# A change to a kernel

A Trainium2 kernel in Tile for eight cores. Each change is traced through the code before it is run; then its result is given, and at the end why.

## The inputs

From the reference program:

~~~python
D_MODEL = 1024
BATCH = 1
SEQ = 1024
DEPTH = 1
CHUNK = 64
EPS = 1e-6
DN_HEADS = 4
DN_DK = 128
DN_DV = 128
DN_QK_W = DN_HEADS * DN_DK
DN_V_W = DN_HEADS * DN_DV
DN_QKV_W = 2 * DN_QK_W + DN_V_W
CONV_WIDTH = 4
SWA_Q_HEADS = 8
SWA_KV_HEADS = 2
SWA_HEAD_DIM = 64
SWA_Q_W = SWA_Q_HEADS * SWA_HEAD_DIM
SWA_KV_W = SWA_KV_HEADS * SWA_HEAD_DIM
SWA_WINDOW = 128
SWA_WINDOW_CHUNKS = SWA_WINDOW // CHUNK
PEER_HEADS = 8
PEER_N_KEYS = 128
PEER_N_EXPERTS = PEER_N_KEYS * PEER_N_KEYS
PEER_D_KEY = 256
PEER_D_HALF = PEER_D_KEY // 2
PEER_TOPK = 16
PEER_TOKEN_BLOCK = 128
IN_SIZES = (DN_QKV_W, DN_HEADS, DN_HEADS, DN_V_W, SWA_Q_W, SWA_KV_W, SWA_KV_W, D_MODEL, D_MODEL)
IN_WIDTH = sum(IN_SIZES)
kernel_name = 'hybrid_deltanet_swa_peer_block'
_drawn_inputs = setup_float32
def setup_float32(seed: int = 0) -> dict:
    key = jax.random.key(0)
    ks = jax.random.split(key, 24)
    f32 = jnp.float32
    L = DEPTH
    D = D_MODEL
    def nrm(k, shape, scale):
        return jax.random.normal(k, shape, f32) * scale
    dt = jnp.exp(jax.random.uniform(ks[8], (L, DN_HEADS), f32, math.log(1e-3), math.log(1e-1)))
    return {
        'x': nrm(ks[0], (BATCH, SEQ, D), 1.0),
        'c': nrm(ks[1], (BATCH, D), 1.0),
        'ada_w': nrm(ks[2], (L, D, 6 * D), 0.5 * D ** -0.5),
        'ada_b': nrm(ks[3], (L, 6 * D), 0.02),
        'norm1_gain': 1.0 + nrm(ks[4], (L, D), 0.02),
        'w_in': nrm(ks[5], (L, D, IN_WIDTH), D ** -0.5),
        'conv_w': nrm(ks[6], (L, DN_QKV_W, CONV_WIDTH), CONV_WIDTH ** -0.5),
        'dn_a_log': jnp.log(jax.random.uniform(ks[7], (L, DN_HEADS), f32, 1.0, 16.0)),
        'dn_dt_bias': dt + jnp.log(-jnp.expm1(-dt)),
        'dn_out_gain': 1.0 + nrm(ks[9], (L, DN_DV), 0.02),
        'swa_sinks': nrm(ks[10], (L, SWA_Q_HEADS), 1.0),
        'w_dn_up': nrm(ks[11], (L, DN_V_W, D), DN_V_W ** -0.5),
        'w_swa_up': nrm(ks[12], (L, SWA_Q_W, D), SWA_Q_W ** -0.5),
        'w_out': nrm(ks[13], (L, D, D), D ** -0.5),
        'norm2_gain': 1.0 + nrm(ks[14], (L, D), 0.02),
        'peer_w_q': nrm(ks[15], (L, D, PEER_HEADS * PEER_D_KEY), D ** -0.5),
        'peer_sub_keys': nrm(ks[16], (L, PEER_HEADS, 2, PEER_N_KEYS, PEER_D_HALF), PEER_D_HALF ** -0.5),
        'peer_u': nrm(ks[17], (L, PEER_N_EXPERTS, D), D ** -0.5),
        'peer_v': nrm(ks[18], (L, PEER_N_EXPERTS, D), PEER_HEADS ** -0.5),
        'final_gain': 1.0 + nrm(ks[19], (D,), 0.02),
    }
def setup_float32(seed=0):
    import zlib
    import numpy as np
    out = dict(_drawn_inputs(seed))
    spreads = {}
    factors = {'ada_b': 3.793,
     'norm1_gain': 8.0,
     'dn_out_gain': 8.0,
     'swa_sinks': 8.0,
     'norm2_gain': 51.134,
     'final_gain': 7.845}
    for name, (base, spread) in spreads.items():
        noise = np.random.default_rng([zlib.crc32(name.encode()), seed]).standard_normal(out[name].shape)
        drawn = base * np.exp(spread * noise) if base else spread * noise
        out[name] = __import__('jax').numpy.asarray(drawn.astype(out[name].dtype))
    for name, factor in factors.items():
        out[name] = (out[name] * factor).astype(out[name].dtype)
    return out
def setup_inputs():
    return {k: jnp.asarray(v).astype(jnp.bfloat16) for k, v in setup_float32(0).items()}
~~~

## The kernel

This version passes the check below. Parts that the changes do not touch are left out, as marked.

~~~python
from contextlib import ExitStack
import ml_dtypes
import numpy as np
import concourse.bass as bass
from concourse import mybir
F32, BF, F16 = mybir.dt.float32, mybir.dt.bfloat16, mybir.dt.float16
I32, U32, U16 = mybir.dt.int32, mybir.dt.uint32, mybir.dt.uint16
ACT = mybir.ActivationFunctionType
ALU = mybir.AluOpType
AX = mybir.AxisListType.X
GROUPS = [list(range(8))]
ALL8 = ("core_a", "core_b", "hbm")
EPS = 1e-6
def input_shard_spec():
    return {
        "ada_w": (None, None, ALL8),
        "ada_b": (None, ALL8),
        "peer_u": (None, ALL8, None),
        "peer_v": (None, ALL8, None),
    }
def _consts():
    p = np.arange(128)[:, None]
# ... lines 23 to 43 left out
def kernel(tc, ins, outs):
# ... lines 45 to 51 left out
    V = nc.vector
    G = nc.gpsimd
    with ExitStack() as top:
        cp = top.enter_context(tc.tile_pool(name="cp", bufs=1))
        psp = top.enter_context(tc.tile_pool(name="psp", bufs=8, space=bass.MemoryType.PSUM))
        def bank(shape, dt=F32):
            n = int(np.prod(shape[1:]))
            t = psp.tile([128, 2048 // mybir.dt.size(dt)], dt, tag="bank", name="bank")
            ap = t[:, 0:n]
            if len(shape) == 3:
                ap = ap.rearrange("p (a b) -> p a b", a=shape[1])
            return ap
        ar = top.enter_context(tc.tile_pool(name="ar", bufs=1))
        ARENA = 187
        def A(off, shape, dt, name):
            size = int(np.prod(shape[1:])) * mybir.dt.size(dt)
            assert off * 1024 + size <= ARENA * 1024, name
            return ar.tile(shape, dt, name=name, offset=int(off * 1024))
        def bump(start, end):
            cur = [start * 1024]
            def alloc(shape, dt, name):
                size = int(np.prod(shape[1:])) * mybir.dt.size(dt)
                o = cur[0]
                cur[0] += (size + 31) // 32 * 32
                assert cur[0] <= end * 1024, (name, cur[0] / 1024)
                return ar.tile(shape, dt, name=name, offset=o)
            return alloc
        act_copy = nc.scalar.copy
        dve_copy = V.tensor_copy
        ET = mybir.EngineType
        top.enter_context(tc.manual_schedule(engines={ET.PE, ET.DVE, ET.Activation, ET.SP}))
        a_idp, a_blob, a_fl = _consts()
        idp = cp.tile([128, 256], BF, name="idp")
        blob = cp.tile([128, 1664], BF, name="blob")
        vec = cp.tile([24, 128], BF, name="vec")
        vec2 = cp.tile([14, 128], BF, name="vec2")
        flg = cp.tile([128, 2], F32, name="flg")
# ... lines 89 to 99 left out
        QH = bump(80, 112)
# ... lines 101 to 104 left out
        def xload(i):
            nc.sync.dma_start(xh[:, 1 + 2 * i:3 + 2 * i, :], xin[bass.ds(half * 512 + 256 * i, 256), :].rearrange("(a p) d -> p a d", p=128))
        nc.sync.dma_start(idp[:], nc.inline_tensor(a_idp, "idp_t")[:, :])
        adw = ins["ada_w"][0].rearrange("(k p) c -> p k c", p=128)
        def adaload(i):
            nc.sync.dma_start(ada[:, 2 * i:2 * i + 2, :], adw[:, 2 * i:2 * i + 2, :])
# ... lines 111 to 120 left out
        def wqkv_load(ct, k0=0, k1=8):
            nc.sync.dma_start(wqkv[:, k0:k1, ct * 128:(ct + 1) * 128], win[:, k0:k1, bass.ds(ct * 512 + head * 128, 128)])
        mhalf = cp.tile([128, 8], F32, name="mhalf")
        G.memset(mhalf[:], -0.5)
        onesbf = cp.tile([128, 128], BF, name="onesbf")
        G.memset(onesbf[:], 1.0)
        epst = cp.tile([128, 2], F32, name="epst")
        G.memset(epst[:, 0:1], EPS)
        G.memset(epst[:, 1:2], -0.5 * float(np.log(128.0)))
        cw = cp.tile([128, 3, 4], BF, name="cw")
        adt = cp.tile([128, 8], BF, name="adt")
        snk = cp.tile([128, 8], BF, name="snk")
        gdn128 = cp.tile([128, 128], BF, name="gdn128")
        gate_t = cp.tile([128, 16], F16, name="gate_t")
        wqkv_load(1)
        def loads_before_mod():
            wqkv_load(0)
            nc.sync.dma_start(cw[:], ins["conv_w"][0].rearrange("(a r) j -> r a j", a=3)[bass.ds(head * 128, 128), :, :])
            nc.sync.dma_start(wab[:], win[:, :, 1536:1544])
            nc.sync.dma_start(flg[:], nc.inline_tensor(a_fl, "flg_t")[bass.ds(pid, 1), :, :].rearrange("o p f -> p (o f)"))
        def loads_after_mod():
            nc.sync.dma_start(adt[:, 0:4], ins["dn_a_log"][0, :].partition_broadcast(128))
            nc.sync.dma_start(adt[:, 4:8], ins["dn_dt_bias"][0, :].partition_broadcast(128))
            wqkv_load(2)
            nc.sync.dma_start(blob[:], nc.inline_tensor(a_blob, "blob_t")[:, :])
            nc.sync.dma_start(snk[:], ins["swa_sinks"][0, :].partition_broadcast(128))
            nc.sync.dma_start(gdn128[:], ins["dn_out_gain"][0, :].partition_broadcast(128))
        def w_cols(c0, n):
            return (8, n), win[:, :, c0:c0 + n]
# ... lines 150 to 164 left out
        W = {}
        def wload(*names):
            for name in names:
                off, ((a, b), src) = jobs[name]
                W[name] = A(off, [128, a, b], BF, name)
                nc.sync.dma_start(W[name][:], src)
        DL = bump(112, 151)
        xown = DL([128, 1024], BF, "xown")
        xoT = cp.tile([128, 8, 128], BF, name="xoT")
        ptb = [bank([128, 2, 512], F16) for _ in range(4)]
        pth = bank([128, 8, 64], F16)
        ssq = cp.tile([128, 5], F32, name="ssq")
        rs = cp.tile([128, 5], F32, name="rs")
# ... lines 178 to 181 left out
        def norm_stat(i):
            n = 64 if i == 0 else 128
            xi = xh[0:n, i, :]
            if i in (2, 4):
                V.scalar_tensor_tensor(junk2[:], xi, 1.0, xi, ALU.mult, ALU.mult, accum_out=ssq[:, i:i + 1])
            else:
                act(junk[0:n, :], xi, ACT.Square, accum_out=ssq[0:n, i:i + 1])
        def norm_rs(i, w=1):
            n, c = 64 if i == 0 else 128, slice(i, i + w)
            V.tensor_scalar(ssq[0:n, c], ssq[0:n, c], 1.0 / 1024, EPS, ALU.mult, ALU.add)
            G.tensor_tensor(rs[0:n, c], ssq[0:n, c], mhalf[0:n, 0:w], ALU.pow)
        def norm_scale(i, xn):
            n = 64 if i == 0 else 128
            V.tensor_scalar(xn[0:n, :], xh[0:n, i, :], rs[0:n, i:i + 1], None, ALU.mult)
        def norm_post(i, xn):
            for k in range(8):
                if i == 0:
                    nc.tensor.transpose(pth[:, k, :], xn[0:64, k * 128:(k + 1) * 128], id16[0:64, 0:64])
                else:
                    nc.tensor.transpose(ptb[k // 2][:, k % 2, (i - 1) * 128:i * 128], xn[:, k * 128:(k + 1) * 128], id16)
        vT = cp.tile([128, 38], F32, name="vT")
        sc = cp.tile([128, 8], F16, name="sc")
        pvec = bank([128, 38], BF)
        pwarm = bank([128, 512])
        def warm(n):
            for _ in range(n):
                mm(pwarm[:, 0:256], id_bf, idp[:], start=True, stop=True)
# ... lines 209 to 212 left out
        def mod_mm(k0, k1):
            for k in range(k0, k1):
                for i in range(6):
                    mm(pmod[:, i:i + 1], ada[:, k, i * 128:(i + 1) * 128], sc[:, k:k + 1], start=k == 0 and i == 0, stop=k == 7 and i == 5)
        mod_mm(0, 4)
        warm(14)
# ... lines 219 to 225 left out
        norm_rs(3, 2)
        dve_copy(vT[:], pvec)
        norm_post(1, xns[1])
        norm_post(2, xns[0])
# ... lines 230 to 232 left out
        modo = cp.tile([128, 6], F32, name="modo")
        V.tensor_tensor(modo[:], pmod, vT[:, 24:30], ALU.add)
        modr = cp.tile([128, 8, 6], F32, name="modr")
        def exchange(dst, src, pat, **kw):
            with tc.collective(replica_groups=GROUPS, shared_outs=[dst], sems=1) as cc:
                (recv,) = cc.sems
                inc = cc.remote_dma_broadcast_einops(dst, src, remote_sem=recv, **{kw["kind"]: pat})
                cc.wait_inc(recv, inc, acquire=[dst])
        def allgather(dst, src, pat):
            exchange(dst, src, pat, kind="repeat")
        def alltoall(dst, src, pat):
            exchange(dst, src, pat, kind="rearrange")
# ... lines 245 to 259 left out
        gs1 = cp.tile([128, 8], F32, name="gs1")
        V.scalar_tensor_tensor(gs1[:], mod[:, 8:16], 1.0, vT[:, 8:16], ALU.add, ALU.mult)
        for k in range(8):
            o, i = hT[:, k, 64:576], ptb[k // 2][:, k % 2, :]
            if k in (2, 3, 6):
                act(o, i, ACT.Identity, bias=mod[:, k:k + 1], scale=gs1[:, k:k + 1])
            else:
                V.tensor_scalar(o, i, gs1[:, k:k + 1], mod[:, k:k + 1], ALU.mult, ALU.add)
        norm_scale(0, xns[0])
        wload("sq", "skv")
        nc.sync.dma_start(xown[:], xin[bass.ds(pid * 128, 128), :])
        wload("g0", "g1", "z", "g2")
        htmp = A(44, [128, 8, 64], F32, "htmp")
        gs2 = cp.tile([128, 8], F32, name="gs2")
        def halo():
            norm_post(0, xns[0])
            V.tensor_tensor(htmp[:], pth, gs1[:].unsqueeze(2).to_broadcast([128, 8, 64]), ALU.mult)
            V.tensor_tensor(hT[:, :, 0:64], htmp[:], mod[:, 0:8].unsqueeze(2).to_broadcast([128, 8, 64]), ALU.add)
            V.scalar_tensor_tensor(gs2[:], mod[:, 32:40], 1.0, vT[:, 16:24], ALU.add, ALU.mult)
            G.tensor_copy(hO[:], hT[:, :, bass.ds(head * 128, 192)])
        OW = bump(151, 183)
# ... lines 281 to 288 left out
        MG = bump(154, 166)
# ... lines 290 to 296 left out
        UT = A(0, [128, 16, 8, 128], BF, "UT")
# ... lines 298 to 300 left out
        nmx = cp.tile([128, 8], F32, name="nmx")
        den = cp.tile([128, 8], F32, name="den")
        snf = cp.tile([128, 8], F32, name="snf")
        ngm = cp.tile([128, 8], F32, name="ngm")
        es = cp.tile([128, 8], F32, name="es")
        held, issued = [], [False]
        def freed(name):
            if issued[0]:
                wload(name)
            else:
                held.append(name)
        def gate(name, dst):
            w = W[name]
            p = bank([128, 512])
            for k in range(8):
                mm(p, hO[:, k, 64:192], w[:, k, :], start=k == 0, stop=k == 7)
                if k % 2 and k < 7:
                    yield
            act(dst, p, ACT.Tanh, scale=0.5)
            if name == "z":
                V.scalar_tensor_tensor(dst, dst, 1.0, p, ALU.add, ALU.mult)
                G.tensor_scalar(dst, dst, 0.5, None, ALU.mult)
                G.tensor_tensor(gz[:], dst.rearrange("p (a b) -> p a b", a=4), gdn128[:].unsqueeze(1).to_broadcast([128, 4, 128]), ALU.mult)
            else:
                G.tensor_scalar(dst, dst, 0.5, 0.5, ALU.mult, ALU.add)
            yield
        def fillers():
            w = W["sq"]
            psq = bank([128, 4, 128])
            for i in range(4):
                for k in range(8):
                    mm(psq[:, i, :], w[:, k, i * 128:(i + 1) * 128], hO[:, k, 64:192], start=k == 0, stop=k == 7)
                if i == 1:
                    yield
            act_copy(sqT[:], psq)
            wload("g3")
            yield
            w = W["skv"]
# ... lines 339 to 341 left out
            for kv in range(2):
                act_copy(skT[0:64, 0, kv, :], psk[kv * 64:kv * 64 + 64, :])
                dve_copy(skT[64:128, 1, kv, :], psk[kv * 64:kv * 64 + 64, :])
            yield
            psv = bank([128, 2, 128])
            for k in range(8):
                mm(psv[:, 0, :], hO[:, k, 0:128], w[:, k, 128:256], start=k == 0, stop=k == 7)
            for k in range(8):
                mm(psv[0:64, 1, :], hO[:, k, 128:192], w[:, k, 128:256], start=k == 0, stop=k == 7)
            act_copy(sv[:, 0, :], psv[:, 0, :])
            dve_copy(sv[0:64, 1, :], psv[0:64, 1, :])
            wload("wsu")
            yield
            yield from gate("g0", sgd[:, 0:512])
            yield from gate("g1", sgd[:, 512:1024])
            V.tensor_tensor(es[:], ngm[:], snf[:], ALU.subtract)
            act(es[:], es[:], ACT.Exp)
            V.tensor_tensor(den[:], den[:], es[:], ALU.add)
            V.reciprocal(den[:], den[:])
            for hb in range(2):
                pt0 = bank([128, 4, 128], F16)
                pt1 = bank([128, 4, 128], F16)
                for h in range(4):
                    nc.tensor.transpose(pt0[:, h, :], pr[:, hb * 4 + h, 0:128], id16)
                for h in range(4):
                    nc.tensor.transpose(pt1[0:64, h, :], pr[:, hb * 4 + h, 128:192], id16)
                act_copy(prT[:, hb * 4:hb * 4 + 4, 0, :], pt0)
                dve_copy(prT[0:64, hb * 4:hb * 4 + 4, 1, :], pt1[0:64])
                yield
            p = bank([128, 8, 128], BF)
            for k in range(8):
                nc.tensor.transpose(p[:, k, :], xown[:, k * 128:(k + 1) * 128], id_bf)
            dve_copy(xoT[:], p)
            yield
            pos = bank([128, 8, 64])
            for h in range(8):
                kv = slice((h // 4) * 64, (h // 4 + 1) * 64)
                mm(pos[:, h, :], prT[:, h, 0, :], sv[:, 0, kv], start=True, stop=False)
                mm(pos[:, h, :], prT[:, h, 1, :], sv[:, 1, kv], start=False, stop=True)
            V.tensor_tensor(osw[:], pos, den[:].unsqueeze(2).to_broadcast([128, 8, 64]), ALU.mult)
            yield
            yield from gate("g2", sgs[:, 0:512])
            pt = bank([128, 4, 128], F16)
            oswf = osw[:].rearrange("p a b -> p (a b)")
            for j in range(4):
                nc.tensor.transpose(pt[:, j, :], oswf[:, j * 128:(j + 1) * 128], id16)
            act_copy(oswT[:], pt)
            yield
        def s_fillers():
            for i in range(4):
                pb = bank([128, 2, 192])
                for j in range(2):
                    mm(pb[:, j, :], sqT[:, i, :], skT[:, j, i // 2, :], start=True, stop=False)
                    mm(pb[:, j, :], id_bf, smask[:], start=False, stop=True)
                V.tensor_reduce(nmx[:, 2 * i:2 * i + 2], pb, AX, ALU.max)
                V.scalar_tensor_tensor(ngm[:, 2 * i:2 * i + 2], nmx[:, 2 * i:2 * i + 2], -0.125, snf[:, 2 * i:2 * i + 2], ALU.mult, ALU.min)
                yield
                for j in range(2):
                    h = 2 * i + j
                    act(pr[:, h, :], pb[:, j, :], ACT.Exp, bias=ngm[:, h:h + 1], scale=0.125, accum_out=den[:, h:h + 1])
            yield
        def u_fillers():
            for i in range(4):
                un = W[f"u{i}"]
                for j in range(8):
                    p = bank([128, 4, 128], BF)
                    for k in range(4):
                        kk = (j % 2) * 4 + k
                        nc.tensor.transpose(p[:, k, :], un[:, j // 2, kk * 128:(kk + 1) * 128], id_bf)
                    UEVAC(UT[:, 4 * i + j // 2, (j % 2) * 4:(j % 2) * 4 + 4, :], p)
                    if j == 7 and i == 0:
                        freed("wq2")
                    yield
        nue = [0]
        def UEVAC(o, i):
            nue[0] += 1
            (act_copy if nue[0] % 3 == 0 or nue[0] > 10 else dve_copy)(o, i)
        def fill_sk():
            sk = W["sk"]
            ps = [bank([128, 8, 128], BF) for _ in range(2)]
            for n in range(2):
                for j in range(8):
                    nc.tensor.transpose(ps[n][:, j, :], sk[:, n * 8 + j, :], id_bf)
            def ev():
                for n in range(2):
                    dve_copy(sbT[:, n * 8:(n + 1) * 8, :], ps[n])
            return ev
        gens = {"f": fillers(), "u": u_fillers(), "s": s_fillers(), "z": gate("z", zth[:])}
        def fill(n=1, g="f"):
            for _ in range(n):
                next(gens[g], None)
        yT, pre, pcs = {}, {}, {}
        phalo = bank([128, 3, 4])
        nT = {}
        pps = {}
        def proj_mm(ct, n0=0, n1=8):
            if n0 == 0:
                pps[ct] = bank([128, 512])
            for n in range(n0, n1):
                k = (0, 2, 1, 3, 4, 5, 6, 7)[n]
                mm(pps[ct], wqkv[:, k, ct * 128:(ct + 1) * 128], hT[:, k, 64:576], start=n == 0, stop=n == 7)
        def proj_ev(ct):
            pre[ct] = QH([128, 516], F16, f"pre{ct}")
            dve_copy(pre[ct][:, 3:515], pps[ct])
        def proj_halo(cts):
            for ct in cts:
                for k in range(8):
                    mm(phalo[:, ct, 0:3], wqkv[:, k, ct * 128:(ct + 1) * 128], hT[:, k, 61:64], start=k == 0, stop=k == 7)
        def halo_ev(ct):
            V.tensor_scalar(pre[ct][:, 0:3], phalo[:, ct, 0:3], flg[:, 0:1], None, ALU.mult)
        def conv(ct):
            pc = bank([128, 512])
            for j in range(4):
                mm(pc, diag[:, ct * 4 + j, :], pre[ct][:, j:j + 512], start=j == 0, stop=j == 3)
            y = QH([128, 512], F16, f"yT{ct}")
            yT[ct] = y
            if ct == 2:
                vth = DL([128, 512], F32, "vth")
                act(vth[:], pc, ACT.Tanh, scale=0.5)
                V.scalar_tensor_tensor(y[:], vth[:], 1.0, pc, ALU.add, ALU.mult)
                return
            act(y[:], pc, ACT.Silu)
            if ct < 2:
                sq = QH([128, 512], BF, f"sq{ct}")
                V.tensor_tensor(sq[:], y[:], y[:], ALU.mult)
                pcs[ct] = sq
        lrs = {}
        def l2n_ln(ct):
            pq = bank([128, 512])
            mm(pq, onesbf[:], pcs[ct][:], start=True, stop=True)
            lrs[ct] = QH([128, 512], F32, f"lr{ct}")
            act(lrs[ct][:], pq, ACT.Ln, bias=epst[:, 0:1])
        def l2n_exp(ct):
            lr = lrs[ct]
            if ct == 0:
                act(lr[:], lr[:], ACT.Exp, scale=-0.5, bias=epst[:, 1:2])
            else:
                act(lr[:], lr[:], ACT.Exp, scale=-0.5)
            if ct == 1:
                l2n_mul(1)
        def l2n_mul(ct):
            n = DL([128, 512], F16, f"nT{ct}")
            V.tensor_tensor(n[:], yT[ct][:], lrs[ct][:], ALU.mult)
            nT[ct] = n
        proj_mm(1)
        proj_ev(1)
        halo()
        proj_mm(0)
        proj_ev(0)
        proj_halo((1, 0))
# ... lines 492 to 497 left out
        abs_ = cp.tile([128, 4, 8], F32, name="abs_")
        dve_copy(abs_[:], pab)
        av = cp.tile([128, 4], F32, name="av")
        bv = cp.tile([128, 4], F32, name="bv")
        hd = cp.tile([128, 2], F32, name="hd")
        dve_copy(av[:].unsqueeze(2), abs_[:, :, bass.ds(head, 1)])
        dve_copy(bv[:].unsqueeze(2), abs_[:, :, bass.ds(head + 4, 1)])
        dve_copy(hd[:, 0:1], adt[:, bass.ds(head, 1)])
        dve_copy(hd[:, 1:2], adt[:, bass.ds(head + 4, 1)])
        beta = cp.tile([128, 4], F32, name="beta")
        nbeta = cp.tile([128, 4], F32, name="nbeta")
# ... lines 509 to 511 left out
        sp1 = cp.tile([128, 4], F32, name="sp1")
        sp2 = cp.tile([128, 4], F32, name="sp2")
        ld = cp.tile([128, 4], F32, name="ld")
# ... lines 515 to 524 left out
        ea = cp.tile([128, 1], F32, name="ea")
# ... lines 526 to 537 left out
        gg = cp.tile([128, 16], F32, name="gg")
        V.tensor_scalar(gg[:, 0:4], pg[:, 0:4], -1.0, None, ALU.mult)
        V.tensor_tensor(gg[:, 4:8], pg[:, 4:8], gg[:, 0:4], ALU.add)
        eg = cp.tile([128, 12], F32, name="eg")
# ... lines 542 to 562 left out
        def bc4(m):
            return m.unsqueeze(1).to_broadcast([128, 4, 128])
        zbuf = {t: [DL([128, 4, 128], F16, f"{t}{i}") for i in range(2)] for t in ("z", "zt", "P")}
        zo, Pt, Wt, TT = (DL([128, 4, 128], F16, t) for t in ("zo", "Pt", "Wt", "TT"))
        z, P = zbuf["z"][0], zbuf["P"][0]
        V.tensor_tensor(z[:], tz[:], bc4(maskd), ALU.mult)
        G.tensor_tensor(zo[:], tz[:], bc4(masko), ALU.mult)
        l2n_ln(0)
        l2n_exp(0)
        act(eg[:, 0:8], pg, ACT.Exp)
        act(eg[:, 8:12], gg[:, 4:8], ACT.Exp)
        eG = DL([128, 512], F32, "eG")
        act(eG[:], pgb.rearrange("p a b -> p (a b)"), ACT.Exp)
        nc.scalar.preload_act_table_set("exp_and_others")
        kN = DL([128, 4, 128], F16, "kN")
        vN = DL([128, 4, 128], F16, "vN")
        EV = (act_copy, dve_copy)
        def transp2(src, t, h, ev=None):
            pt = bank([128, 2, 128], F16)
            for i in range(2):
                nc.tensor.transpose(pt[:, i, :], src[:, 2 * h + i, :], id16)
            (ev or EV[h])(t[:, 2 * h:2 * h + 2, :], pt)
        def mul2(pairs, t, h, ev=None):
            pt = bank([128, 2, 128])
            for i in range(2):
                c = 2 * h + i
                for n, (a, b) in enumerate(pairs):
                    mm(pt[:, i, :], a if a is id16 else a[:, c, :], b[:, c, :], start=n == 0, stop=n == len(pairs) - 1)
            (ev or EV[h])(t[:, 2 * h:2 * h + 2, :], pt)
        zt = zbuf["zt"][0]
        fill(2)
        for h in range(2):
            transp2(z, zt, h, dve_copy)
        V.tensor_tensor(P[:], z[:], bc4(id16), ALU.add)
        pkn = bank([128, 4, 128], F16)
        for c in range(4):
            nc.tensor.transpose(pkn[:, c, :], kT[:, c * 128:(c + 1) * 128], id16)
        aT = DL([128, 4, 128], F16, "aT")
        qdT = DL([128, 512], F16, "qdT")
        ke = DL([128, 4, 128], F16, "ke")
        kd = DL([128, 4, 128], F16, "kd")
        for lvl in range(5):
            nz, nzt, nP = (zbuf[t][(lvl + 1) % 2] for t in ("z", "zt", "P"))
            for h in range(2):
                mul2([(z, zt)], nzt, h)
                if lvl < 4:
                    mul2([(zt, z)], nz, h, act_copy)
            fill(1, "s" if lvl in (1, 2, 4) else "f")
            if lvl == 0:
                dve_copy(kN[:], pkn)
                V.tensor_tensor(eg[:, 8:12], eg[:, 8:12], beta[:], ALU.mult)
            if lvl == 1:
                l2n_mul(0)
                qT = nT[0]
            if lvl == 3:
                conv(2)
            if lvl == 4:
                vTt = yT[2]
                pvn = bank([128, 4, 128], F16)
                for c in range(4):
                    nc.tensor.transpose(pvn[:, c, :], vTt[:, c * 128:(c + 1) * 128], id16)
                act(vN[:], pvn, ACT.Copy, scale=0.5)
            if lvl == 2:
                G.tensor_tensor(qdT[:], qT[:], eG[:], ALU.mult)
                for c in range(4):
                    G.tensor_scalar(ke[:, c, :], kN[:, c, :], eg[:, c:c + 1], None, ALU.mult)
                for c in range(4):
                    G.tensor_scalar(kd[:, c, :], kN[:, c, :], eg[:, 8 + c:9 + c], None, ALU.mult)
            for h in range(2):
                pt = bank([128, 2, 128])
                for i in range(2):
                    mm(pt[:, i, :], nzt[:, 2 * h + i, :], P[:, 2 * h + i, :], start=True, stop=True)
                V.tensor_tensor(nP[:, 2 * h:2 * h + 2, :], pt, P[:, 2 * h:2 * h + 2, :], ALU.add)
                if h == 0:
                    fill()
            z, zt, P = nz, nzt, nP
        for h in range(2):
            transp2(P, Pt, h)
        pqk = bank([128, 4, 128])
        for c in range(4):
            s = slice(c * 128, (c + 1) * 128)
            mm(pqk[:, c, :], kT[:, s], qT[:, s], start=True, stop=True)
        def aT_mul(c):
            V.scalar_tensor_tensor(aT[:, c, :], pqk[:, c, :], beta[:, c:c + 1], gam[:, c, :], ALU.mult, ALU.mult)
        fill(1, "s")
        for h in range(2):
            mul2([(zo, Pt)], Wt, h)
        aT_mul(0)
        fill()
        for h in range(2):
            mul2([(id16, P), (Wt, P)], TT, h)
        aT_mul(1)
        fill()
        wT = DL([128, 4, 128], F16, "wT")
        wload("wdu", "wou0", "wou1", "u0")
        for h in range(2):
            pwt = bank([128, 2, 128])
            for i in range(2):
                mm(pwt[:, i, :], ke[:, 2 * h + i, :], TT[:, 2 * h + i, :], start=True, stop=True)
            o = wT[:, 2 * h:2 * h + 2, :]
            if h:
                V.tensor_scalar(o, pwt, -1.0, None, ALU.mult)
            else:
                act(o, pwt, ACT.Copy, scale=-1.0)
        aT_mul(2)
        fill()
        fill(1, "s")
        sts = [DL([128, 256], F16, f"st{i}") for i in range(2)]
        vns = [DL([128, 256], F16, f"vn{i}") for i in range(2)]
        osend = DL([128, 8, 256], F16, "osend")
        sall = DL([128, 8, 128], F16, "sall")
        G.memset(osend[:], 0.0)
        st = sts[0]
        G.memset(st[:, 0:128], 0.0)
        G.tensor_scalar(st[:, 128:256], id16, flg[:, 0:1], None, ALU.mult)
        for c in range(4):
            s = slice(c * 128, (c + 1) * 128)
            pv = bank([128, 256])
            mm(pv[:, 0:128], TT[:, c, :], vN[:, c, :], start=True, stop=False)
            mm(pv[:, 0:128], wT[:, c, :], st[:, 0:128], start=False, stop=True)
            mm(pv[:, 128:256], wT[:, c, :], st[:, 128:256], start=True, stop=True)
            vn = vns[c % 2]
            dve_copy(vn[:], pv)
            if c == 0:
                aT_mul(3)
            fill(1, "fz"[c == 0])
            po = bank([128, 256])
            ps2 = bank([128, 256])
            mm(ps2, kd[:, c, :], vn[:], start=True, stop=True)
            mm(po[:, 0:128], qdT[:, s], st[:, 0:128], start=True, stop=False)
            mm(po[:, 0:128], aT[:, c, :], vn[:, 0:128], start=False, stop=True)
            mm(po[:, 128:256], st[:, 128:256], qdT[:, s], start=True, stop=False)
            mm(po[:, 128:256], vn[:, 128:256], aT[:, c, :], start=False, stop=True)
            n16 = sts[(c + 1) % 2]
            V.scalar_tensor_tensor(n16[:], st[:], eg[:, 4 + c:5 + c], ps2, ALU.mult, ALU.add)
            st = n16
            act_copy(osend[:, bass.ds(half * 4 + c, 1), :], po.unsqueeze(1))
            fill(1, "fz"[c != 1])
        orcv = cp.tile([128, 8, 256], F16, name="orcv")
        with tc.collective(replica_groups=GROUPS, shared_outs=[sall[:], orcv[:]], sems=2) as cc:
            r0, r1 = cc.sems
            inc0 = cc.remote_dma_broadcast_einops(orcv[:], osend[:], remote_sem=r0, rearrange="R p S f -> S p R f")
            inc1 = cc.remote_dma_broadcast_einops(sall[:], st[:, 0:128], remote_sem=r1, repeat="R p f -> S p R f")
            cc.wait_inc(r0, inc0, acquire=[orcv[:]])
            cc.wait_inc(r1, inc1, acquire=[sall[:]])
        nc.sync.dma_start(gate_t[0:1, 8:16], sall[0:1, 0, 0:8])
        issued[0] = True
        wload("wq0", "u1", *held)
        fill(30)
        g3f = gate("g3", sgs[:, 512:1024])
        for _ in range(2):
            next(g3f)
        fill(2, "u")
        wdu, wou = W["wdu"], (W["wou0"], W["wou1"])
        def transp4(src, t, ev):
            pt = bank([128, 4, 128], F16)
            for c in range(4):
                nc.tensor.transpose(pt[:, c, :], src[:, c, :], id16)
            ev(t[:], pt)
        pofs = [bank([128, 2, 128]) for _ in range(2)]
        for h in range(4):
            mm(pofs[h // 2][:, h % 2, :], id16, orcv[:, h, 0:128], start=True, stop=False)
            mm(pofs[h // 2][:, h % 2, :], id16, orcv[:, 4 + h, 0:128], start=False, stop=False)
            mm(pofs[h // 2][:, h % 2, :], orcv[:, h, 128:256], sall[:, h, :], start=False, stop=False)
            mm(pofs[h // 2][:, h % 2, :], orcv[:, 4 + h, 128:256], sall[:, h, :], start=False, stop=True)
        oss = cp.tile([128, 4], F32, name="oss")
        osq = MG([128, 4, 128], F32, "osq")
        ojk = MG([128, 128], F32, "ojk")
        for h in range(4):
            act(ojk[:], pofs[h // 2][:, h % 2, :], ACT.Square, accum_out=oss[:, h:h + 1])
        V.tensor_scalar(oss[:], oss[:], 1.0 / 128, EPS, ALU.mult, ALU.add)
        G.tensor_tensor(oss[:], oss[:], mhalf[:, 0:4], ALU.pow)
        for i in range(2):
            V.tensor_tensor(osq[:, 2 * i:2 * i + 2, :], pofs[i], gz[:, 2 * i:2 * i + 2, :], ALU.mult)
        for _ in g3f:
            pass
        freed("sk")
        wsu = W["wsu"]
        pws = [bank([128, 512]) for _ in range(2)]
        def wsu_mm(n, i):
            mm(pws[n], oswT[:, i, :], wsu[:, i, n * 512:(n + 1) * 512], start=i == 0, stop=i == 3)
        def sgy_mul(n):
            V.tensor_tensor(sgy[:, n * 512:(n + 1) * 512], pws[n], sgs[:, n * 512:(n + 1) * 512], ALU.mult)
        for i in range(4):
            wsu_mm(0, i)
        for i in range(4):
            wsu_mm(1, i)
        freed("wq1")
        og = MG([128, 4, 128], F16, "og")
        ogT = MG([128, 4, 128], F16, "ogT")
        for h in range(2):
            V.tensor_scalar(og[:, h, :], osq[:, h, :], oss[:, h:h + 1], None, ALU.mult)
            act(og[:, 2 + h, :], osq[:, 2 + h, :], ACT.Copy, scale=oss[:, 2 + h:3 + h])
        transp2(og, ogT, 1)
        transp2(og, ogT, 0)
        sgy_mul(0)
        fill(1, "u")
        mg = MG([128, 1024], F16, "mg")
        mgT = MG([128, 8, 128], F16, "mgT")
        pmg = [bank([128, 2, 128]) for _ in range(4)]
        def mg_t(n, src, last):
            for i in range(2):
                mm(pmg[n][:, i, :], src[:, n * 256 + i * 128:n * 256 + (i + 1) * 128], id16, start=not last and i == 0, stop=last and i == 1)
            if last:
                act_copy(mgT[:, n * 2:n * 2 + 2, :], pmg[n])
        def wdu_mm(n):
            p = bank([128, 256])
            for i in range(4):
                mm(p, ogT[:, i, :], wdu[:, i, n * 256:(n + 1) * 256], start=i == 0, stop=i == 3)
            V.tensor_tensor(mg[:, n * 256:(n + 1) * 256], p, sgd[:, n * 256:(n + 1) * 256], ALU.mult)
        wdu_mm(0)
        wdu_mm(1)
        sgy_mul(1)
        mg_t(0, sgy, False)
        mg_t(1, sgy, False)
        wdu_mm(2)
        wdu_mm(3)
        freed("wq3")
        mg_t(0, mg, True)
        mg_t(1, mg, True)
        mg_t(2, sgy, False)
        mg_t(3, sgy, False)
        x1T = cp.tile([128, 8, 128], F32, name="x1T")
        sq16 = MG([128, 8, 128], BF, "sq16")
        dg = MG([128, 128], F32, "dg")
        h2n = OW([128, 8, 128], F32, "h2n")
        pw = [bank([128, 4, 128]) for _ in range(2)]
        def wou_mm(d, k):
            mm(pw[d // 4][:, d % 4, :], wou[d // 4][:, k, (d % 4) * 128:(d % 4 + 1) * 128], mgT[:, k, :], start=k == 0 and d % 4 == 0, stop=k == 7 and d % 4 == 3)
        for d in range(8):
            for k in range(2):
                wou_mm(d, k)
        mg_t(2, mg, True)
        mg_t(3, mg, True)
        for d in range(8):
            for k in range(2, 4):
                wou_mm(d, k)
        for h in range(2):
            for d in range(4 * h, 4 * h + 4):
                for k in range(4, 8):
                    wou_mm(d, k)
            for n in (2 * h, 2 * h + 1):
                for d in (2 * n, 2 * n + 1):
                    V.scalar_tensor_tensor(x1T[:, d, :], pw[h][:, d % 4, :], mod[:, 16 + d:17 + d], xoT[:, d, :], ALU.mult, ALU.add)
                act(sq16[:, n * 2:n * 2 + 2, :], x1T[:, n * 2:n * 2 + 2, :], ACT.Square)
        fill(4, "u")
        pss = bank([128, 1])
        for d in range(8):
            mm(pss, sq16[:, d, :], onesbf[:, 0:1], start=d == 0, stop=d == 7)
        xss = cp.tile([128, 2], F32, name="xss")
        V.tensor_scalar(xss[:, 0:1], pss, 1.0 / 1024, EPS, ALU.mult, ALU.add)
        G.tensor_tensor(xss[:, 1:2], xss[:, 0:1], mhalf[:, 0:1], ALU.pow)
        fill(4, "u")
        V.tensor_scalar(dg[:], id32, xss[:, 1:2], None, ALU.mult)
        rsb = bank([128, 1, 128])
        mm(rsb[:, 0, :], ones32, dg[:], start=True, stop=True)
        sk_ev = fill_sk()
        h2T = cp.tile([128, 8, 128], F16, name="h2T")
        for n in range(4):
            d2 = slice(n * 2, n * 2 + 2)
            V.tensor_tensor(h2n[:, d2, :], x1T[:, d2, :], rsb.to_broadcast([128, 2, 128]), ALU.mult)
            for i in range(2):
                k = n * 2 + i
                if i == 0 or n == 2:
                    act(h2T[:, k, :], h2n[:, k, :], ACT.Identity, bias=mod[:, 24 + k:25 + k], scale=gs2[:, k:k + 1])
                else:
                    (G if n == 0 else V).tensor_scalar(h2T[:, k, :], h2n[:, k, :], gs2[:, k:k + 1], mod[:, 24 + k:25 + k], ALU.mult, ALU.add)
        vsrc = ins["peer_v"][0].rearrange("(m p) d -> p m d", p=128)
        h2A = A(112, [128, 8, 1024], F16, "h2A")
        h2f = h2T[:].rearrange("p a b -> p (a b)")
        with tc.collective(replica_groups=GROUPS, shared_outs=[h2A[:]], sems=2) as cc:
            incs = [cc.remote_dma_broadcast_einops(h2A[:, :, i * 512:(i + 1) * 512], h2f[:, i * 512:(i + 1) * 512], remote_sem=cc.sems[i], repeat="R p f -> S p R f") for i in range(2)]
            for i in range(2):
                cc.wait_inc(cc.sems[i], incs[i], acquire=[h2A[:]])
        TK = bump(128, 151)
        TK2 = bump(128, 136)
        PB = bump(151, 187)
        scs = TK([128, 16, 128], F32, "scs")
        qps = [TK([128, 4, 128], F16, f"qp{i}") for i in range(2)]
        qps += [TK([128, 4, 128], F16, f"qp{i}") for i in range(2, 4)]
        def scores(b):
            p2 = bank([128, 4, 128])
            for i in range(4):
                mm(p2[:, i, :], qps[b][:, i, :], sbT[:, b * 4 + i, :], start=True, stop=True)
            act_copy(scs[:, b * 4:b * 4 + 4, :], p2)
        for b in range(4):
            p = bank([128, 4, 128])
            for i in range(4):
                for k in range(8):
                    mm(p[:, i, :], W[f"wq{b}"][:, k, i * 128:(i + 1) * 128], h2T[:, k, :], start=k == 0, stop=k == 7)
            act_copy(qps[b][:], p)
            if b == 0:
                sk_ev()
            if b:
                scores(b - 1)
        scores(3)
        Vw0 = A(96, [128, 16, 512], BF, "Vw0")
        for i in range(2):
            nc.sync.dma_start(Vw0[:, 8 * i:8 * i + 8, :], vsrc[:, 8 * i:8 * i + 8, 0:512])
        wload("u2", "u3")
        actTs = {}
        def actm(m):
            i = m // 4
            if i not in actTs:
                actTs[i] = A(48 + 8 * i, [128, 4, 1024], F16, f"actT{i}")
            return actTs[i][:, m % 4, :]
        h2v = h2A[:].rearrange("p r (k t) -> p k r t", k=8)
        sn = [0]
        def s_units(cnt):
            for _ in range(cnt):
                m, n = sn[0] // 2, sn[0] % 2
                sn[0] += 1
                p = bank([128, 512])
                for k in range(8):
                    mm(p, UT[:, m, k, :], h2v[:, k, 4 * n:4 * n + 4, :], start=k == 0, stop=k == 7)
                act(actm(m)[:, n * 512:(n + 1) * 512], p, ACT.Gelu)
                fill(1, "u")
        svl = TK([128, 16, 16], F32, "svl")
        six = TK([128, 16, 16], U32, "six")
        tmps = [TK([128, 128], F32, f"tmp{i}") for i in range(2)]
        for r in range(16):
            V.max(svl[:, r, 0:8], scs[:, r, :])
            tmp = tmps[r % 2]
            V.match_replace(tmp[:], svl[:, r, 0:8], scs[:, r, :], -3.0e38)
            V.max(svl[:, r, 8:16], tmp[:])
            V.max_index(six[:, r, 0:8], svl[:, r, 0:8], scs[:, r, :])
            V.max_index(six[:, r, 8:16], svl[:, r, 8:16], scs[:, r, :])
        sif = TK([128, 16, 16], F32, "sif")
        V.tensor_copy(sif[:], six[:])
        sv4 = svl[:].rearrange("p (h s) k -> p h s k", s=2)
        si4 = sif[:].rearrange("p (h s) k -> p h s k", s=2)
        i1s = TK([128, 8, 16], F32, "i1s")
        V.tensor_scalar(i1s[:], si4[:, :, 0, :], 128.0, 512.0, ALU.mult, ALU.add)
        NC_ = 50
        cand = TK([128, 8, NC_], F32, "cand")
        code = TK([128, 8, NC_], F32, "code")
        off = 0
        for a in range(8):
            nb = 16 // (a + 1)
            V.tensor_tensor(cand[:, :, off:off + nb], sv4[:, :, 1, 0:nb], sv4[:, :, 0, a:a + 1].to_broadcast([128, 8, nb]), ALU.add)
            G.tensor_tensor(code[:, :, off:off + nb], si4[:, :, 1, 0:nb], i1s[:, :, a:a + 1].to_broadcast([128, 8, nb]), ALU.add)
            off += nb
        V.tensor_tensor(cand[:, :, off:off + 8], sv4[:, :, 0, 8:16], sv4[:, :, 1, 0:1].to_broadcast([128, 8, 8]), ALU.add)
        G.tensor_tensor(code[:, :, off:off + 8], i1s[:, :, 8:16], si4[:, :, 1, 0:1].to_broadcast([128, 8, 8]), ALU.add)
        cv = TK([128, 8, 16], F32, "cv")
        for h in range(8):
            V.max(cv[:, h, 0:8], cand[:, h, :])
            tmp2 = tmps[h % 2][:, 0:NC_]
            V.match_replace(tmp2, cv[:, h, 0:8], cand[:, h, :], -3.0e38)
            V.max(cv[:, h, 8:16], tmp2)
        m_bc = cv[:, :, 0:1].to_broadcast([128, 8, NC_])
        t_bc = cv[:, :, 15:16].to_broadcast([128, 8, NC_])
        e16 = TK([128, 8, 16], F32, "e16")
        V.tensor_tensor(e16[:], cv[:], cv[:, :, 0:1].to_broadcast([128, 8, 16]), ALU.subtract)
        ec = TK2([128, 8, NC_], F32, "ec")
        V.tensor_tensor(ec[:], cand[:], m_bc, ALU.subtract)
        s_units(13)
        act(e16[:], e16[:], ACT.Exp)
        act(ec[:], ec[:], ACT.Exp)
        msk = TK2([128, 8, NC_], F32, "msk")
        V.tensor_tensor(msk[:], cand[:], t_bc, ALU.is_ge)
        ci = TK2([128, 8, NC_], I32, "ci")
        wi = TK2([128, 8, NC_], I32, "wi")
        V.tensor_copy(ci[:], code[:])
        V.tensor_scalar(ci[:], ci[:], 15, None, ALU.logical_shift_left)
        zs = TK([128, 8], F32, "zs")
        V.tensor_reduce(zs[:], e16[:], AX, ALU.add)
        V.reciprocal(zs[:], zs[:])
        w16 = TK2([128, 8, NC_], F16, "w16")
        V.tensor_tensor(w16[:], ec[:], zs[:].unsqueeze(2).to_broadcast([128, 8, NC_]), ALU.mult)
        V.tensor_copy(wi[:], w16[:].bitcast(U16))
        V.tensor_tensor(ci[:], ci[:], wi[:], ALU.bitwise_or)
        key = TK([128, 8, NC_], F32, "key")
# ... lines 936 to 963 left out
        def g_dve():
            g = gn[0]
            if g == 32:
                return
            gn[0] += 1
            o1, o2 = o1s[g % 4], o2s[g % 4]
            for t in range(4):
                tt = g * 4 + t
                V.tensor_scalar(o1[:, t, :], iota, tT[:, 0, tt:tt + 1], None, ALU.is_equal)
                V.tensor_scalar(o2[:, t, :], iota, tT[:, 1, tt:tt + 1], tT[:, 2, tt:tt + 1], ALU.is_equal, ALU.mult)
            oq.append((g, o1, o2))
        def g_group():
# ... lines 976 to 984 left out
            t0 = (g * 4) % 32
            act_copy(gsend[:, :, t0:t0 + 4].rearrange("p i t -> p t i"), p)
            if g % 8 == 7:
                gr.append(A(32 + 8 * (g // 8 % 2), [128, 8, 512], F16, f"gr{g // 8}"))
                alltoall(gr[g // 8][:], gsend[:].rearrange("p i t -> p (i t)").rearrange("p (s f) -> p s f", s=8), "R p S f -> S p R f")
            g_dve()
        def av4(m, q):
            return actm(m).rearrange("p (r t) -> p r t", r=8)[:, :, q * 32:(q + 1) * 32]
        def gate_mul(q, ms):
            gv = gr[q][:].rearrange("p r (m t) -> p m r t", m=16)
            for m in ms:
                a = av4(m, q)
                V.tensor_tensor(a, a, gv[:, m, :, :], ALU.mult)
# ... lines 998 to 1022 left out
        def finish_sum(q):
            x2s = ygs[q % 2]
            V.tensor_reduce(x2s[:], prec[q][:].rearrange("p r (j t) -> p j t r", j=8), AX, ALU.add)
            psum_q[q] = x2s[:]
        def finish_sum_part(q, n0, n1):
            p = bank([128, n1 - n0, 32])
            for r in range(8):
                mm(p.rearrange("p a b -> p (a b)"), id16, prec[q][:, r, n0 * 32:n1 * 32], start=r == 0, stop=r == 7)
            return p
        ytp, sqp = (PB([128, 8, 64], BF, n) for n in ("ytp", "sqp"))
        sq3 = PB([128, 8, 32], BF, "sq3")
        def fin_yt(q):
            if q < 2:
                c = slice(q * 32, (q + 1) * 32)
                return ytp[:, :, c], sqp[:, :, c]
            return yts[q % 2][:], (sqt, sq3)[q % 2][:]
        def fin_x2(q, p, n0, n1):
            P_ = slice(q * 32, (q + 1) * 32)
            d, w = slice(n0, n1), n1 - n0
            x2T = ygs[q % 2]
            yT_, sq_ = fin_yt(q)
            V.tensor_tensor(x2T[:, d, :], p, mod[:, 40 + n0:40 + n1].unsqueeze(2).to_broadcast([128, w, 32]), ALU.mult)
            V.tensor_tensor(x2T[:, d, :], x2T[:, d, :], x1T[:, d, P_], ALU.add)
            act(sq_[:, d, :], x2T[:, d, :], ACT.Square)
            V.tensor_tensor(yT_[:, d, :], x2T[:, d, :], vT[:, 30 + n0:30 + n1].unsqueeze(2).to_broadcast([128, w, 32]), ALU.mult)
        def fin_pe(P_, yT_, sq_, pz, pt, n0, n1):
            for i in range(n0, n1):
                mm(pz[P_, :], sq_[:, i, :], onesbf[:, 0:1], start=i == 0, stop=i == 7)
            for i in range(n0, n1):
                nc.tensor.transpose(pt[i // 4][P_, i % 4, :], yT_[:, i, :], id_bf)
        def fin_out(P_, pz, pt):
            V.tensor_scalar(fss[P_, 0:1], pz[P_, :], 1.0 / 1024, EPS, ALU.mult, ALU.add)
            G.tensor_tensor(fss[P_, 1:2], fss[P_, 0:1], mhalf[P_, 0:1], ALU.pow)
            V.tensor_scalar(yo[P_, 0:512], pt[0][P_].rearrange("p a b -> p (a b)"), fss[P_, 1:2], None, ALU.mult)
            act(yo[P_, 512:1024], pt[1][P_].rearrange("p a b -> p (a b)"), ACT.Copy, scale=fss[P_, 1:2])
            allgather(yall[P_, :, :], yo[P_, :], "R p f -> S p R f")
            nc.sync.dma_start(outv[P_], yall[P_, :, :])
        def fin_banks():
            return bank([128, 1]), [bank([128, 4, 128], BF) for _ in range(2)]
        PQ = {1: slice(0, 64), 2: slice(64, 96), 3: slice(96, 128)}
        for q in range(4):
            part = parts[q % 2]
            fin = None
            for j in range(8):
                g_group()
                p = bank([128, 8, 32])
                vw = Vw0 if j < 4 else Vw1
                for m in range(16):
                    mm(p, vw[:, m, (j % 4) * 128:(j % 4 + 1) * 128], av4(m, q), start=m == 0, stop=m == 15)
                act_copy(part[:, :, j, :], p)
                if q < 3 and j in (5, 6):
                    gate_mul(q + 1, range(8 * (j - 5), 8 * (j - 5) + 8))
                if q > 0 and j == 2:
                    finish_sum(q - 1)
                    fin_x2(q - 1, psum_q[q - 1], 0, 8)
                if (q, j) in ((2, 5), (3, 3)):
                    fin = fin_banks()
                    yT_, sq_ = (ytp[:], sqp[:]) if q == 2 else fin_yt(2)
                    fin_pe(PQ[q - 1], yT_, sq_, *fin, 0, 8)
                    fin_out(PQ[q - 1], *fin)
                if q == 3 and j == 5:
                    prec[q] = precs[q % 2]
                    alltoall(prec[q][:, :, 0:192], part[:, :, 0:6, :].rearrange("p s j t -> p s (j t)"), "R p S f -> S p R f")
            if q < 3:
                prec[q] = precs[q % 2]
                alltoall(prec[q][:], part[:].rearrange("p s j t -> p s (j t)"), "R p S f -> S p R f")
            else:
                alltoall(prec[q][:, :, 192:256], part[:, :, 6:8, :].rearrange("p s j t -> p s (j t)"), "R p S f -> S p R f")
        fin = fin_banks()
# ... lines 1092 to 1096 left out
~~~

## The check

Each version is built for the chip and then run in the instruction-level simulator with its race detector on. The run must end, and the outputs must be finite and agree with the reference within bounds. A version can fail by a data race, a semaphore race, a deadlock, NaN or inf, wrong values, a read of memory that it has not written, or a refusal by the build. The simulator fills memory that was never written with NaN and refuses most reads of bytes that still belong to an earlier tile. Tile gives a tile its slot at its first write; tiles of one tag take their slots in the order in which the code first writes them, while other ready work may be reordered; a deadlock over slots is found when the kernel is built.

## Change 1, to the kernel above

~~~diff
--- before.py
+++ after.py
@@ -415,7 +415,7 @@
         nue = [0]
         def UEVAC(o, i):
             nue[0] += 1
-            (act_copy if nue[0] % 3 == 0 or nue[0] > 10 else dve_copy)(o, i)
+            (act_copy if nue[0] % 3 == 0 or nue[0] > 15 else dve_copy)(o, i)
         def fill_sk():
             sk = W["sk"]
             ps = [bank([128, 8, 128], BF) for _ in range(2)]
@@ -636,6 +636,7 @@
                 if h == 0:
                     fill()
             z, zt, P = nz, nzt, nP
+        fill()
         for h in range(2):
             transp2(P, Pt, h)
         pqk = bank([128, 4, 128])
@@ -805,7 +806,7 @@
                 for d in (2 * n, 2 * n + 1):
                     V.scalar_tensor_tensor(x1T[:, d, :], pw[h][:, d % 4, :], mod[:, 16 + d:17 + d], xoT[:, d, :], ALU.mult, ALU.add)
                 act(sq16[:, n * 2:n * 2 + 2, :], x1T[:, n * 2:n * 2 + 2, :], ACT.Square)
-        fill(4, "u")
+        fill(5, "u")
         pss = bank([128, 1])
         for d in range(8):
             mm(pss, sq16[:, d, :], onesbf[:, 0:1], start=d == 0, stop=d == 7)
@@ -849,17 +850,20 @@
             p = bank([128, 4, 128])
             for i in range(4):
                 for k in range(8):
+                    if b == i == 0 and k in (2, 4, 5):
+                        fill(1, "u")
                     mm(p[:, i, :], W[f"wq{b}"][:, k, i * 128:(i + 1) * 128], h2T[:, k, :], start=k == 0, stop=k == 7)
             act_copy(qps[b][:], p)
             if b == 0:
                 sk_ev()
             if b:
                 scores(b - 1)
+        fill(1, "u")
         scores(3)
+        wload("u2", "u3")
         Vw0 = A(96, [128, 16, 512], BF, "Vw0")
         for i in range(2):
             nc.sync.dma_start(Vw0[:, 8 * i:8 * i + 8, :], vsrc[:, 8 * i:8 * i + 8, 0:512])
-        wload("u2", "u3")
         actTs = {}
         def actm(m):
             i = m // 4
~~~

### Trace

1. Hunks in order:
 - `UEVAC`: threshold 10 becomes 15, moving some UT evacuations between ACT and DVE.
 - A `fill()` after the level loop: one extra step of generator "f".
 - `fill(4, "u")` becomes `fill(5, "u")`: one more u step, one bank.
 - wq loop: three u steps inside the k loop at b = i = 0, k = 2, 4, 5, and one before `scores(3)`.
 - `wload("u2", "u3")` moves ahead of the Vw0 DMAs on the SP queue.

2. UEVAC. The u steps before `s_units` were 2+1+4+4 = 11. They are now 2+1+5+4+3+1 = 16. Evacuations 11, 13 and 14 go to DVE; 12, 15 and 16 go to ACT. Both engines may read PSUM and write SBUF, and the output is bf16 in SBUF. Legal.

3. Extra f step: number the yields of `fillers`.
 - sq: `if i == 1: yield` is 1, after `wload("g3")` is 2.
 - skv: after the skT copies 3, after `wload("wsu")` 4. Three lines there are left out. The names used around them require a bank for `psk` and its matmuls, and no yield shows.
 - `gate("g0", ...)`: k = 1, 3, 5 and the end, so 5 to 8. g1: 9 to 12.
 - Step 13 resumes with `V.tensor_tensor(es[:], ngm[:], snf[:], ALU.subtract)`, Exp, `V.tensor_tensor(den[:], den[:], es[:], ALU.add)`, reciprocal, then the hb = 0 transposes.

4. Count the f calls. `fill(2)` gives 2. Level 0: `fill(1, ... else "f")` is 3 and h == 0 is 4. Level 1: 5. Level 2: 6. Level 3: 7 and 8. Level 4: 9. The old code then had 10 after `aT_mul(0)`, 11 after `aT_mul(1)` and 12 after `aT_mul(2)`, ending exactly at the end of g1. With the new call these become 10 (new), 11, 12 and 13. So step 13 now runs at the `fill()` directly after `aT_mul(2)`.

5. Which s steps have run by then? Levels 1, 2 and 4 give s1 to s3. `fill(1, "s")` after `pqk` gives s4. The fifth is the line directly after that `fill()`. In `s_fillers` the yield stands between `ngm` and the Exp acts: s4 runs the acts for i = 2 and the scores and `ngm` for i = 3. The acts for i = 3, with `accum_out=den[:, h:h + 1]` for h = 6 and 7, run only at s5.

6. Is `den[:, 6:8]` written before step 13 reads all of `den[:]`? `den` is `cp.tile([128, 8], F32, name="den")`, with no memset printed. Its printed writers are the accum outputs, for h = 0 to 5 so far, and the lines in `fillers` itself. DVE and ACT are under `manual_schedule`, so emission order holds; dependency tracking orders the later accum write behind this read, and does not move it before. Columns 6 and 7 are therefore read unwritten. Old code: step 13 came in the c loop, after s5.

7. Could unseen lines save it? A left-out `fill()` would only move step 13 earlier. A left-out yield in `fillers` would delay it, but its three missing lines are filled by the bank, loop and matmul.

8. Consequence past the read: the add and reciprocal process NaN bytes in columns 6 and 7. s5 then overwrites those columns with raw sums, lacking the sink term and the reciprocal, since accum outputs here replace (`ssq` and `oss` are used without clearing). Even past the first complaint, heads 6 and 7 would be scaled by a sum instead of its inverse. `pr` heads 0 to 3, read at hb = 0, are written by s3; hb = 1 comes after s5.

9. u steps. The eighth now falls in `fill(5, "u")`, calling `freed("wq2")` after u0's last transposes; `issued[0]` is already True. Steps 9 to 16 use u1, loaded by `wload("wq0", "u1", *held)`. Step 16 ends at i = 1, j = 7; `W["u2"]` is first taken by step 17, in `s_units`, after the moved load. Closed.

10. Interleaved transposes in the wq loop: `p` is an open group, while each u step takes its own bank, and two live tiles never share one. As the Trainium skill's PSUM page states, `first_mm` clears only its own bank's bits, so p's partial sum stands. Live banks: ps twice, p and three u banks, six of eight, with their evacuations emitted ahead of later demands. Closed.

11. Moved load: it stays after the last wq readers. Vw0 lies at 96 to 112 KiB and was formerly loaded before u2 and u3 yet read later, so the regions cannot coincide. UT index m needs 2(m+1) steps; unit c has 16+c. Closed.

12. Forecast: the fault met first, and on every schedule, is the read of `den[:, 6:8]` before any write, caused by the added `fill()`. It should be reported as an unwritten read; NaN on the way is the nearest alternative name, wrong values next.

Verdict before the run: it reads memory that it has not written, or goes out of bounds (chance of passing: 4 in 100).

### Result

The version read memory that it had not written, or went out of bounds.

~~~text
concourse.bass_interp.WorkerFailure: Worker process crashed during simulation: 1 (exit code 1), 2 (exit code 1), 3 (exit code 1), 4 (exit code 1), 5 (exit code 1), 6 (exit code 1), 7 (exit code 1), 8 (exit code 1)
Worker 1 raised RuntimeError: Attempt to read data for sbuf tensor den_375 (id: 65) accessed memory that's partially uninitialized
(The other workers' errors are in this exception's `raised`, and on stderr.)
~~~

## Trying a fix

Steps 5 and 6 found this fault: the message names `den`, whose columns 6 and 7 are still unwritten when filler step 13 adds `es`. The repair must emit the fifth s step first; swapping the two fills after `aT_mul(2)` does so and keeps the added `fill()`.

~~~diff
--- before.py
+++ after.py
@@ -667,6 +667,6 @@
                 act(o, pwt, ACT.Copy, scale=-1.0)
         aT_mul(2)
+        fill(1, "s")
         fill()
-        fill(1, "s")
         sts = [DL([128, 256], F16, f"st{i}") for i in range(2)]
         vns = [DL([128, 256], F16, f"vn{i}") for i in range(2)]
~~~

All eight columns of `den` are now written before the sink term and reciprocal, and later filler steps keep their order. Banks stay within eight: `pqk`, two `pwt`, `pt0` and `pt1` at the swap, with the last `pb` finished first. The remaining risk is `prT` or `osw`, whose placement is left out: an earlier first write could take bytes of a tile still read in the c loop. Chance of passing: 86 in 100.

The patched version passed the check.

The run confirms the swap: with the fifth s step emitted first, the check passes. The patch cures the fault and gives up no added step: filler step 13 stays directly ahead of the c loop, the added `fill()` remains, and no other printed place needs mending. The feared clash over `prT` or `osw`, whose placement is left out, did not show. The other hunks passed only together, none tested alone, and the patched version was not run on a chip.

## Why change 1 failed

The rule comes from the check: a read like this add's, of bytes that were never written, is refused. A step that reads a whole tile must therefore follow every step of the other generator that writes a part of it. Before the change nothing but the count of `fill()` calls protected these lines: "f" step 12 stood after `aT_mul(2)`, and step 13 came at c = 1, after the fifth "s" step.

A chip would be harmed (not run): the late sums would land in columns 6 and 7 after the add and reciprocal, so heads 6 and 7 would be scaled by a wrong factor.

The trace in hindsight. The forecast was right, by the true cause. Steps 4 and 5 decided it, and step 6 turned their order into the unwritten columns. Recounted, the f steps, the s steps, the 11 and 16 u steps and the evacuations that change engine (11, 13, 14) agree. Step 3 rested on three left-out lines of `fillers`, and both the message and the pass after the swap fit its count. Step 7 weighed only left-out "f" steps and yields of `fillers`; a `fill(1, "s")` among the left-out lines would have brought the fifth s step forward, and the message rules that out. Step 8's "accum outputs here replace" was inferred from the uncleared `ssq` and `oss`. Step 11's "the regions cannot coincide" was argued from the old load order, the offsets in `jobs` being left out; the patched version keeps the moved load and passes, so no failure came of it there.

To carry over. When a `fill()` call is added to a kernel that interleaves generators, count the steps of every generator up to each call, and check that a step reading a whole tile still follows the last step of the other generator that writes its columns.
